# A change to a kernel

A Trainium2 kernel in Tile for eight cores. Each change is traced through the code before it is run; then its result is given, and at the end why.

## The inputs

From the reference program:

~~~python
D_MODEL = 1024
BATCH = 1
SEQ = 512
DEPTH = 2
N_EVEN = (DEPTH + 1) // 2
N_ODD = DEPTH // 2
EPS = 1e-6
GLA_HEADS = 4
GLA_DK = 64
GLA_DV = 128
GLA_RANK = 16
GLA_TAU = 16.0
GLA_CHUNK = 64
GLA_QK = GLA_HEADS * GLA_DK
GLA_V = GLA_HEADS * GLA_DV
SWA_HEADS = 8
SWA_KV_HEADS = 2
SWA_HEAD_DIM = 64
SWA_GROUP = SWA_HEADS // SWA_KV_HEADS
WINDOW = 128
SWA_BLOCK = 128
SWA_Q = SWA_HEADS * SWA_HEAD_DIM
SWA_KV = SWA_KV_HEADS * SWA_HEAD_DIM
N_BUCKETS = 32
MAX_DISTANCE = 128
IN_SPLITS = (GLA_QK, GLA_QK, GLA_V, GLA_V, GLA_RANK, SWA_Q, SWA_KV, SWA_KV)
IN_COLS = GLA_QK + GLA_QK + GLA_V + GLA_V + GLA_RANK + SWA_Q + SWA_KV + SWA_KV
MIX_OUT = GLA_V + SWA_Q
POOL_WINDOWS = (2, 4, 8, 16)
POOL_GROUP = D_MODEL // 4
D_FF = 4 * D_MODEL
kernel_name = "hybrid_gla_swa_pool_adaln"
_drawn_inputs = setup_float32
def setup_float32(seed: int = 0) -> dict:
    key = jax.random.key(0)
    ks = jax.random.split(key, 17)
    f32 = jnp.float32
    nrm = lambda k, s: jax.random.normal(k, s, f32)
    return {
        "x": nrm(ks[0], (BATCH, SEQ, D_MODEL)),
        "c": nrm(ks[1], (BATCH, D_MODEL)),
        "norm_w": 1.0 + 0.05 * nrm(ks[2], (DEPTH, 2, D_MODEL)),
        "ada_w": nrm(ks[3], (DEPTH, 2, D_MODEL, 3 * D_MODEL)) * (0.5 * D_MODEL ** -0.5),
        "ada_b": 0.01 * nrm(ks[4], (DEPTH, 2, 3 * D_MODEL)),
        "attn_w_in": nrm(ks[5], (N_EVEN, D_MODEL, IN_COLS)) * D_MODEL ** -0.5,
        "gla_w_gate": nrm(ks[6], (N_EVEN, GLA_RANK, GLA_QK)) * GLA_RANK ** -0.5,
        "gla_b_gate": 0.1 * nrm(ks[7], (N_EVEN, GLA_QK)),
        "gla_norm_w": 1.0 + 0.05 * nrm(ks[8], (N_EVEN, GLA_DV)),
        "attn_sinks": 0.5 * nrm(ks[9], (N_EVEN, SWA_HEADS)),
        "attn_w_out": nrm(ks[10], (N_EVEN, MIX_OUT, D_MODEL)) * MIX_OUT ** -0.5,
        "rel_bias": 0.5 * nrm(ks[11], (N_BUCKETS, SWA_HEADS)),
        "pool_w": nrm(ks[12], (N_ODD, 4, POOL_GROUP, POOL_GROUP)) * POOL_GROUP ** -0.5,
        "pool_scale": 1.0 + 0.1 * nrm(ks[13], (N_ODD, D_MODEL)),
        "mlp_w1": nrm(ks[14], (DEPTH, D_MODEL, D_FF)) * D_MODEL ** -0.5,
        "mlp_w2": nrm(ks[15], (DEPTH, D_FF, D_MODEL)) * D_FF ** -0.5,
        "final_norm_w": 1.0 + 0.05 * nrm(ks[16], (D_MODEL,)),
    }
def setup_float32(seed=0):
    import zlib
    import numpy as np
    out = dict(_drawn_inputs(seed))
    spreads = {}
    factors = {'gla_b_gate': 7.136,
     'gla_norm_w': 7.063,
     'attn_sinks': 8.0,
     'rel_bias': 2.931,
     'pool_scale': 3.237}
    for name, (base, spread) in spreads.items():
        noise = np.random.default_rng([zlib.crc32(name.encode()), seed]).standard_normal(out[name].shape)
        drawn = base * np.exp(spread * noise) if base else spread * noise
        out[name] = __import__('jax').numpy.asarray(drawn.astype(out[name].dtype))
    for name, factor in factors.items():
        out[name] = (out[name] * factor).astype(out[name].dtype)
    return out
def setup_inputs():
    return {k: jnp.asarray(v).astype(jnp.bfloat16) for k, v in setup_float32(0).items()}
~~~

## The kernel

This version passes the check below.

~~~python
import numpy as np
import ml_dtypes
import concourse.bass as bass
from concourse import mybir
A = mybir.AluOpType
AF = mybir.ActivationFunctionType
AX = mybir.AxisListType
BF = mybir.dt.bfloat16
F32 = mybir.dt.float32
U16 = mybir.dt.uint16
ALL = [list(range(8))]
EIGHT = ("core_a", "core_b", "hbm")
NH = 2
T = 256
NB = 2
NCH = 4
TS = 32
HALO = 16
W = TS + HALO
EPS = 1e-6
NEG = -1e30
def input_shard_spec():
    return {
        "ada_w": (None, None, None, EIGHT),
        "ada_b": (None, None, EIGHT),
        "attn_sinks": (None, EIGHT),
        "rel_bias": (None, EIGHT),
        "attn_w_out": (None, None, EIGHT),
        "mlp_w1": (None, None, EIGHT),
        "mlp_w2": (None, EIGHT, None),
    }
def _t5_bucket(dist):
    d = np.maximum(dist, 1).astype(np.float64)
    large = 16 + (np.log(d / 16) / np.log(128 / 16) * 16).astype(np.int32)
    large = np.minimum(large, 31)
    return np.where(dist < 16, dist, large).astype(np.int32)
def _tables():
    tab = np.zeros((128, 712), np.float32)
    idn, oh, msk = tab[:, 0:128], tab[0:33, 128:512], tab[:, 512:712]
    idn[:] = np.eye(128)
    msk[:, 192:200] = (np.arange(8)[None, :] == np.arange(128)[:, None] // 16)
    j = np.arange(128)[:, None] % 64
    msk[:, 0:64] = (np.arange(64)[None, :] >= j)
    msk[:, 64:192] = np.eye(128)[::-1]
    m = np.arange(384)
    dist = 255 - m
    ok = (dist >= 0) & (dist < 128)
    bk = _t5_bucket(np.maximum(dist, 0))
    oh[0:32] = (bk[None, :] == np.arange(32)[:, None]) & ok[None, :]
    oh[32] = np.where(ok, 0.0, NEG)
    cnt = np.ones((8 * NH, 8 * TS), np.float32)
    for hf in range(NH):
        for r in range(8):
            t = hf * T + r * TS + np.arange(TS)
            for c in range(8):
                w = 2 << (c // 2)
                cnt[hf * 8 + r, c * TS:(c + 1) * TS] = -1.0 / np.minimum(t + 1, w)
    b = ml_dtypes.bfloat16
    return tab.astype(b), cnt.astype(b)
def kernel(tc, ins, outs):
    nc = tc.nc
    out = outs[0]
    pid = nc.partition_id()
    V, S, G, PE, SP = nc.vector, nc.scalar, nc.gpsimd, nc.tensor, nc.sync
    tab_np, cnt_np = _tables()
    tab_d = nc.inline_tensor(tab_np, name="const_tab")
    cnt_d = nc.inline_tensor(cnt_np, name="cnt_tab")
    ET = mybir.EngineType
    with tc.manual_schedule(engines={ET.PE, ET.Activation, ET.DVE}), \
            tc.sbuf_pool(name="sb", bufs=1) as sb, tc.sbuf_pool(name="wk", bufs=2) as wk, \
            tc.psum_pool(name="pa", bufs=2) as pa, tc.psum_pool(name="ps", bufs=6) as ps:
        def bank(shape, dt=F32, name="bank"):
            return ps.tile(shape, dt, name=name, tag="bank")
        def accb(shape, name):
            return pa.tile(shape, F32, name=name, tag="acc")
        def tl(shape, dt, name, tag=None):
            return sb.tile(shape, dt, name=name, tag=tag or name)
        share = {"L1": "lg", "rs1": "og", "x4": "pr", "fin": "osq", "xq4": "xq", "x3b": "U"}
        def wt(shape, dt, name):
            return wk.tile(shape, dt, name=name, tag=share.get(name, name))
        def after(inst, dep):
            if dep is not None:
                tc.add_manual_dep(inst.ins, dep.ins.name, mybir.DependencyInfo(mybir.DependencyClass.Sync, mybir.DependencyReason.DATA), reason="pace")
            return inst
        def ld(dst, src, dep=None, q=None):
            return after((q or SP).dma_start(out=dst, in_=src), dep)
        def col(ap):
            return ap.rearrange("(p o) -> p o", o=1)
        S.preload_act_table_set("natural_log_exp_and_others")
        c_sb = tl([128, 8], BF, "c_sb")
        ld(c_sb[:], ins["c"][0, :].rearrange("(p k) -> p k", p=128))
        tab = tl([128, 712], BF, "tab")
        ident, oh, msk = tab[:, 0:128], tab[0:33, 128:512], tab[:, 512:712]
        h64 = (pid // 2) * 64
        wg = tl([128, 64], BF, "wg")
        ld(wg[:], ins["gla_w_gate"][0, :, bass.ds(h64, 64)].unsqueeze(0).to_broadcast([8, 16, 64]), q=S)
        vec = tl([44, 128], BF, "vec")
        ld(vec[32:44, :], ins["ada_b"].rearrange("l s (j p) -> (l s j) p", p=128), q=S)
        ld(vec[0:32, :], ins["norm_w"].rearrange("l s (k p) -> (l s k) p", p=128), q=S)
        xs = tl([128, 4, 1024], BF, "xs", "bigA")
        xv = ins["x"][0].rearrange("(n p) d -> p n d", p=128)
        ld(xs[:, 0:2], xv[:, 0:2])
        ada0 = tl([128, 8, 384], BF, "ada0", "ada0")
        ld(ada0[:], ins["ada_w"][0, 0].rearrange("(p k) n -> p k n", p=128))
        ld(tab[:], tab_d[:, :])
        wv = ins["attn_w_in"][0].rearrange("(k p) n -> p k n", p=128)
        h64 = (pid // 2) * 64
        wlr = tl([128, 8, 16], BF, "wlr")
        ld(wlr[:], wv[:, :, 1536:1552])
        Win = tl([128, 8, 9, 64], BF, "Win", "bigD")
        for n in (2, 3):
            ld(xs[:, n], xv[:, n])
        rel = tl([33, 1], BF, "rel")
        V.memset(rel[32:33, :], 1.0)
        ld(rel[0:32, :], ins["rel_bias"][:, :], q=S)
        mask = msk[:, 0:64].bitcast(U16)
        flip = msk[:, 64:192]
        bd = tl([128, 8, 64], BF, "bd")
        G.tensor_tensor(out=bd[:], in0=wg[:].unsqueeze(1).to_broadcast([128, 8, 64]), in1=msk[:, 192:200].unsqueeze(2).to_broadcast([128, 8, 64]), op=A.mult)
        bg = tl([128, 1], BF, "bg")
        V.memset(bg[:], 0.0)
        ld(bg[0:64, :], col(ins["gla_b_gate"][0, bass.ds(h64, 64)]), q=G)
        epst = tl([128, 1], F32, "epst")
        V.memset(epst[:], EPS)
        ones1 = tl([128, 128], BF, "ones1")
        V.memset(ones1[:], 1.0)
        ones_dv = tl([128, 128], BF, "ones_dv")
        V.memset(ones_dv[:], 1.0 / 128)
        ones_d = tl([128, 128], BF, "ones_d")
        V.memset(ones_d[:], 1.0 / 1024)
        reset = tl([64, 512], F32, "reset")
        V.memset(reset[:], 1.0)
        V.memset(reset[:].rearrange("p (n c) -> p n c", c=64)[:, :, 0:1], 0.0)
        zero = tl([128, 128], BF, "zero")
        V.memset(zero[:], 0.0)
        bandA = tl([128, 2, 256], BF, "bandA")
        V.memset(bandA[:, 0, 0:128], NEG)
        def warm(n, early=False):
            wb = bank([128, 512], name="warm")
            for _ in range(n):
                if early:
                    PE.matmul(wb[:], lhsT=ones1[:], rhs=ones1[:].unsqueeze(1).to_broadcast([128, 4, 128]), start=True, stop=True)
                else:
                    PE.matmul(wb[:], lhsT=ident, rhs=tab[:, 0:512], start=True, stop=True)
        def allgather(dst, src, pat, stream):
            with tc.collective(replica_groups=ALL, shared_outs=[dst], sems=1, stream=stream) as cc:
                n = cc.remote_dma_broadcast_einops(dst, src, remote_sem=cc.sems[0], repeat=pat)
                cc.wait_inc(cc.sems[0], n, acquire=[dst])
        ce = tl([128, 8], F32, "ce")
        S.activation(out=ce[:], in_=c_sb[:], func=AF.Exp, scale=-1.0)
        cd = tl([128, 8], F32, "cd")
        V.tensor_scalar(out=cd[:], in0=ce[:], scalar1=1.0, scalar2=None, op0=A.add)
        V.reciprocal(out=cd[:], in_=cd[:])
        sc = tl([128, 8], BF, "sc")
        V.tensor_tensor(out=sc[:], in0=cd[:], in1=c_sb[:], op=A.mult)
        vecT = None
        def load_vecT():
            nonlocal vecT
            vecT_p = bank([128, 44], BF, "vecT_p")
            PE.transpose(vecT_p[:], vec[:], ident[0:44, 0:44])
            vecT = tl([128, 60], F32, "vecT")
            V.tensor_copy(vecT[:, 0:44], vecT_p[:])
        mods = [None] * 4
        Avec = [None] * 4
        ada123 = tl([128, 3, 8, 384], BF, "ada123", "ada123")
        ada = [ada0[:]] + [ada123[:, i] for i in range(3)]
        def gemv(idx, name, now=True):
            n = len(idx)
            p = accb([128, 3 * n], "gemv_p") if False else bank([128, 3 * n], F32, "gemv_p")
            for a, i in enumerate(idx):
                for j in range(3):
                    for k in range(8):
                        PE.matmul(p[:, 3 * a + j:3 * a + j + 1], lhsT=ada[i][:, k, j * 128:(j + 1) * 128],
                                  rhs=sc[:, k:k + 1], start=(k == 0), stop=(k == 7))
            snd = tl([128, 3 * n], F32, "snd" + name)
            rcv = tl([128, 8, 3 * n], F32, "rcv" + name)
            def send():
                dep = V.tensor_tensor(out=snd[:], in0=p[:], in1=vecT[:, 32 + 3 * idx[0]:32 + 3 * idx[0] + 3 * n], op=A.add)
                allgather(rcv[:], snd[:], "R p f -> S p R f", "m")
                return dep
            def finish():
                for a, i in enumerate(idx):
                    m = tl([128, 24], F32, f"mod{i}")
                    V.tensor_copy(m[:].rearrange("p (r j) -> p r j", j=3), rcv[:, :, 3 * a:3 * a + 3])
                    mods[i] = m
                    av = tl([128, 8], F32, f"A{i}")
                    V.scalar_tensor_tensor(out=av[:], in0=m[:, 8:16], scalar=1.0, in1=vecT[:, 8 * i:8 * i + 8], op0=A.add, op1=A.mult)
                    Avec[i] = av
            return (send() if now else send), finish
        ssq = tl([128, 4], F32, "ssq")
        rst0 = tl([128, 4], F32, "rst0")
        bst = tl([128, 2, 2, 6], F32, "bst")
        lst0 = tl([128, 4], F32, "lst0")
        xn = tl([128, 4, 1024], BF, "xn", "bigB")
        xT = [None] * 2
        warm(8, True)
        ext = tl([1, 384], BF, "ext")
        band_ld = lambda: ld(bandA[:, 1, :], bass.AP(ext.tensor, ext[:].offset, [list(ext[:].ap[0]), [1, 128], [1, 256]]), q=G)
        def stats_dve(n2, q):
            b = (1, 2)[n2]
            V.bn_stats(out=bst[:, n2, q, :], in_=xs[:, b, q * 512:(q + 1) * 512])
            if q == 1:
                mv = tl([128, 2], F32, f"mv{n2}")
                V.bn_aggr(out=mv[:], in_=bst[:, n2])
                V.scalar_tensor_tensor(out=ssq[:, b:b + 1], in0=mv[:, 0:1], scalar=mv[:, 0:1], in1=mv[:, 1:2], op0=A.mult, op1=A.add)
        def stats_act(n2):
            a = (0, 3)[n2]
            junk = tl([128, 1024], BF, "junk", "sg")
            S.activation(out=junk[:], in_=xs[:, a, :], func=AF.Square, scale=1.0 / 32, accum_out=ssq[:, a:a + 1])
        def rstd(n2):
            sl = slice(2 * n2, 2 * n2 + 2)
            S.activation(out=lst0[:, sl], in_=ssq[:, sl], func=AF.Ln, bias=epst[:, 0:1])
            S.activation(out=rst0[:, sl], in_=lst0[:, sl], func=AF.Exp, scale=-0.5)
        def norm0(n2, ns=(0, 1)):
            for n in [2 * n2 + i for i in ns]:
                V.tensor_scalar(out=xn[:, n, :], in0=xs[:, n, :], scalar1=rst0[:, n:n + 1], scalar2=None, op0=A.mult)
        def norm(n2, n):
            if xT[n2] is None:
                b0, b1 = [bank([128, 4, 256], BF, "xT_p") for _ in range(2)]
                b2 = bank([128, 1, 256], BF, "xT_p") if n2 == 0 else b1[:, 3:4]
                xT[n2] = [b0[:, k] for k in range(4)] + [b1[:, k] for k in range(3)] + [b2[:, 0]]
            for k in range(8):
                PE.transpose(xT[n2][k][:, (n % 2) * 128:(n % 2) * 128 + 128], xn[:, n, k * 128:(k + 1) * 128], ident)
        def evac(n2, dve, act):
            ts = slice(n2 * T, n2 * T + T)
            for k in dve:
                V.tensor_scalar(out=hT[:, k, ts], in0=xT[n2][k], scalar1=Avec[0][:, k:k + 1], scalar2=mods[0][:, k:k + 1], op0=A.mult, op1=A.add)
            for k in act:
                S.activation(out=hT[:, k, ts], in_=xT[n2][k], func=AF.Identity, scale=Avec[0][:, k:k + 1], bias=mods[0][:, k:k + 1])
        stats_act(0)
        stats_dve(0, 0)
        stats_dve(0, 1)
        rstd(0)
        warm(4, True)
        gemv0, mod0_finish = gemv([0], "a", False)
        load_vecT()
        dep0 = gemv0()
        norm0(0)
        wl_p = bank([128, 128], BF, "wlrT_p")
        PE.transpose(wl_p[:], wlr[:].rearrange("p k r -> p (k r)"), ident)
        ep = bank([1, 384], F32, "ext_p")
        PE.matmul(ep[:], lhsT=rel[:], rhs=oh, start=True, stop=True)
        wlrT = tl([128, 128], BF, "wlrT")
        S.copy(wlrT[:], wl_p[:])
        S.copy(ext[:], ep[:])
        band_ld()
        norm(0, 0)
        wp = bank([128, 8, 64], F32, "wp")
        PE.matmul(wp[:], lhsT=wlrT[:], rhs=bd[:], start=True, stop=True)
        S.copy(Win[:, :, 7, :], wp[:])
        norm(0, 1)
        warm(3)
        oth = pid + 1 - (pid % 2) * 2
        for blk, off in ((8, pid * 64 + 1024), (2, h64 + 256), (3, (pid // 4) * 64 + 2064), (0, h64), (1, pid * 64 + 1552),
                         (4, oth * 64 + 512), (5, pid * 64 + 512), (6, (pid // 4) * 64 + 2192)):
            ld(Win[:, :, blk, :], wv[:, :, bass.ds(off, 64)], dep0)
        gnw = tl([128, 1], BF, "gnw")
        ld(gnw[64:128, :], col(ins["gla_norm_w"][0, bass.ds((pid % 2) * 64, 64)]), q=G)
        sink = tl([128, 1], BF, "sink")
        ld(sink[:], ins["attn_sinks"][0:1, 0:1].to_broadcast([128, 1]), q=G)
        vec2 = tl([16, 128], BF, "vec2")
        ld(vec2[0:8, :], ins["final_norm_w"].rearrange("(k p) -> k p", p=128), q=G)
        ld(vec2[8:16, :], ins["pool_scale"][0].rearrange("(k p) -> k p", p=128), q=G)
        wout = tl([128, 8, 128], BF, "wout")
        wov = ins["attn_w_out"][0]
        def ld_ada(i, dep):
            ld(ada[i], ins["ada_w"][i // 2, i % 2].rearrange("(p k) n -> p k n", p=128), dep)
        w1 = [tl([128, 8, 512], BF, f"w1_{l}") for l in range(2)]
        w2 = [tl([128, 4, 1024], BF, f"w2_{l}") for l in range(2)]
        def ld_w1(l, dep, ks=range(8)):
            k = slice(ks[0], ks[-1] + 1)
            ld(w1[l][:, k, :], ins["mlp_w1"][l].rearrange("(k p) n -> p k n", p=128)[:, k, :], dep)
        def ld_w2(l, dep, ms=range(4)):
            m = slice(ms[0], ms[-1] + 1)
            ld(w2[l][:, m, :], ins["mlp_w2"][l].rearrange("(m p) n -> p m n", p=128)[:, m, :], dep)
        ld_ada(1, dep0)
        ld(wout[64:128, :, :], wov[0:512, :].rearrange("(r p) n -> p r n", p=64), dep0)
        ld(wout[0:64, :, :], wov[512:1024, :].rearrange("(r p) n -> p r n", p=64), dep0)
        ld_w1(0, dep0)
        pw = tl([128, 4, 2, 256], BF, "pw")
        ic = tl([128, NH, 8, TS], BF, "ic")
        xo = tl([128, 4, 128], BF, "xo")
        G.tensor_copy(xo[:], xs[:, :, bass.ds(pid * 128, 128)])
        hT = tl([128, 8, 512], BF, "hT", "bigC")
        mod0_finish()
        stats_dve(1, 0)
        evac(0, (0, 1, 2, 3, 7), (4, 5, 6))
        stats_act(1)
        stats_dve(1, 1)
        bgf = tl([128, 1], F32, "bgf")
        G.tensor_copy(bgf[:], bg[:])
        G.tensor_copy(bandA[:, 0, 128:256], bandA[:, 1, 128:256])
        skT = tl([128, 128 + 512], BF, "skT")
        Vt = tl([128, 4, 192], BF, "Vt")
        Z = tl([64, 8, 128], F32, "Zst", "Z")
        stb = tl([64, 8, 128], BF, "stbt", "stb")
        aT = tl([128, 4, 128], BF, "aT")
        G.memset(aT[:], 0.0)
        XT1 = tl([128, 8, HALO + 512], BF, "XT1")
        G.memset(XT1[:, :, 0:HALO], 0.0)
        Uall = tl([128, NH, 8, T], BF, "Uall", "bigE")
        xres = tl([128, 512], BF, "xres")
        gnf = tl([128, 1], F32, "gnf")
        sinkf = tl([128, 1], F32, "sinkf")
        G.tensor_copy(sinkf[:], sink[:])
        G.tensor_copy(gnf[64:128, :], gnw[64:128, :])
        sps = [accb([128, 2, 256], "s_p") for _ in range(2)]
        ab = tl([128, 512], F32, "abt", "ab")
        mn = tl([128, 512], F32, "mn")
        ls = tl([128, 512], F32, "ls")
        sq = tl([128, 512], BF, "sq")
        bs, eb, enb = tl([64, 512], F32, "bs"), tl([64, 512], F32, "eb"), tl([64, 512], F32, "enb")
        qt, kt = tl([64, 512], BF, "qt"), tl([64, 512], BF, "kt")
        qtd = tl([64, 512], BF, "qtd")
        sg = tl([128, 512], F32, "sg", "sg")
        gsl = tl([128, 512], F32, "gsl")
        p3s, p2s, p1s = [None] * 2, [None] * 2, [None] * 2
        hs = [slice(h * T, h * T + T) for h in range(2)]
        order = ((0, 4, 1, 5, 2, 6, 3, 7), (0, 4, 1, 5, 2, 6, 3, 7))
        def proj(ps_, h, i, part=(0, 8)):
            if part[0] == 0:
                ps_[h] = bank([128, T], name="proj")
            for a in range(*part):
                k = order[h][a]
                PE.matmul(ps_[h][:], lhsT=Win[:, k, i:i + 2, :], rhs=hT[:, k, hs[h]], start=(a == 0), stop=(a == 7))
        def gate1(h):
            t, p = hs[h], p3s[h]
            S.activation(out=ab[:, t], in_=p[:], func=AF.Abs, bias=bgf[:, 0:1])
            S.activation(out=ab[:, t], in_=ab[:, t], func=AF.Exp, scale=-1.0)
            V.tensor_scalar(out=mn[:, t], in0=p[:], scalar1=bgf[:, 0:1], scalar2=0.0, op0=A.add, op1=A.min)
        def gate1b(h):
            S.activation(out=gsl[64:128, hs[h]], in_=p3s[h][64:128, :], func=AF.Copy, scale=gnf[64:128, 0:1])
        def gate2(h):
            t = hs[h]
            S.activation(out=ab[:, t], in_=ab[:, t], func=AF.Ln, bias=1.0)
            V.tensor_tensor(out=ls[:, t], in0=mn[:, t], in1=ab[:, t], op=A.subtract)
        def gate3(h):
            t = hs[h]
            S.activation(out=sg[64:128, t], in_=ls[64:128, t], func=AF.Exp)
            G.tensor_tensor(out=gsl[64:128, t], in0=gsl[64:128, t], in1=sg[64:128, t], op=A.mult)
        def keys(h):
            S.copy(skT[64:128, 128 + h * T:128 + h * T + T], p2s[h][64:128, :])
        def queries(h):
            S.activation(out=sq[64:128, hs[h]], in_=p1s[h][64:128, :], func=AF.Copy, scale=0.125)
        def scan(h):
            t = slice(h * T, h * T + T)
            V.tensor_tensor_scan(out=bs[:, t], data0=reset[:, t], data1=ls[0:64, t], initial=0.0, op0=A.mult, op1=A.add)
        def exps(h):
            t = slice(h * T, h * T + T)
            S.activation(out=enb[:, t], in_=bs[:, t], func=AF.Exp, scale=-1.0 / 16)
            S.activation(out=eb[:, t], in_=bs[:, t], func=AF.Exp, scale=1.0 / 16)
        def mk_k(h):
            t = slice(h * T, h * T + T)
            V.tensor_tensor(out=kt[:, t], in0=p2s[h][0:64, :], in1=enb[:, t], op=A.mult)
        def mk_q(h):
            t = slice(h * T, h * T + T)
            V.scalar_tensor_tensor(out=qt[:, t], in0=p1s[h][0:64, :], scalar=0.125, in1=eb[:, t], op0=A.mult, op1=A.mult)
            decayed(h)
        def decayed(h):
            n0 = 4 * h + (h == 0)
            n = 4 * h + 4 - n0
            v = lambda t_, o: t_[:, (n0 + o) * 64:(n0 + o + n) * 64].rearrange("p (n c) -> p n c", c=64)
            G.tensor_tensor(out=v(qtd, 0), in0=v(qt, 0), in1=v(eb, -1)[:, :, 63:64].to_broadcast([64, n, 64]), op=A.mult)
        def values(b, act=True):
            pv = bank([128, 192], name="pv")
            for k in range(8):
                PE.matmul(pv[:], lhsT=hT[:, k, b * 128:(b + 1) * 128], rhs=Win[:, k, 4:7, :], start=(k == 0), stop=(k == 7))
            if act:
                S.copy(Vt[:, b, :], pv[:])
            else:
                return lambda: V.tensor_copy(Vt[:, b, :], pv[:])
        pr, pT, mx, nm, sm, se, den, U, dsb, apb, opb = ([None] * 2 for _ in range(11))
        def scores(h):
            sp_ = sps[h]
            for j in range(2):
                b = 2 * h + j
                lq = sq[64:128, b * 128:(b + 1) * 128]
                if b == 0:
                    PE.matmul(sp_[:, j, 128:256], lhsT=lq, rhs=skT[64:128, 128:256], start=False, stop=False)
                else:
                    PE.matmul(sp_[:, j, :], lhsT=lq, rhs=skT[64:128, b * 128:b * 128 + 256], start=False, stop=(j == 1))
        def smax(h):
            mx[h], nm[h], sm[h], se[h] = (wt([128, 2], F32, n) for n in ("mx", "nm", "sm", "se"))
            V.tensor_reduce(out=mx[h][:], in_=sps[h][:], axis=AX.X, op=A.max)
        def smax2(h):
            V.tensor_scalar(out=nm[h][:], in0=mx[h][:], scalar1=sinkf[:, 0:1], scalar2=-1.0, op0=A.max, op1=A.mult)
        def soft(h, js=range(2)):
            if js[0] == 0:
                pr[h] = wt([128, 2, 256], BF, "pr")
            for j in js:
                S.activation(out=pr[h][:, j, :], in_=sps[h][:, j, :], func=AF.Exp, bias=nm[h][:, j:j + 1], accum_out=sm[h][:, j:j + 1])
            if js[-1] == 1:
                S.activation(out=se[h][:], in_=nm[h][:], func=AF.Exp, bias=sinkf[:, 0:1])
        def soft2(h):
            den[h] = wt([128, 2], F32, "den")
            V.tensor_tensor(out=den[h][:], in0=sm[h][:], in1=se[h][:], op=A.add)
            V.reciprocal(out=den[h][:], in_=den[h][:])
            for j in range(2):
                V.tensor_scalar(out=pr[h][:, j, :], in0=pr[h][:, j, :], scalar1=den[h][:, j:j + 1], scalar2=None, op0=A.mult)
        tps = [None] * 2
        def soft3(h, now=True):
            tp = tps[h] = bank([128, 4, 128], BF, "pT_p")
            for j in range(4):
                PE.transpose(tp[:, j, :], pr[h][:, j // 2, (j % 2) * 128:(j % 2) * 128 + 128], ident)
            if now:
                soft3b(h)
        def soft3b(h):
            pT[h] = wt([128, 4, 128], BF, "pT")
            (V.tensor_copy if h == 0 else S.copy)(pT[h][:], tps[h][:])
        def swa_out(h):
            U[h] = wt([128, T], BF, "U")
            swo = bank([64, T], name="swo")
            for j in range(2):
                b = 2 * h + j
                o_ = swo[:, j * 128:(j + 1) * 128]
                if b > 0:
                    PE.matmul(o_, lhsT=Vt[:, b - 1, 128:192], rhs=pT[h][:, 2 * j, :], start=True, stop=False)
                PE.matmul(o_, lhsT=Vt[:, b, 128:192], rhs=pT[h][:, 2 * j + 1, :], start=(b == 0), stop=True)
            S.copy(U[h][0:64, :], swo[:])
        def warm_abk(n):
            for _ in range(n):
                PE.matmul(abk[0][:].rearrange("p a c -> p (a c)"), lhsT=ident, rhs=tab[:, 0:384], start=True, stop=True)
        ken, abk, obs, ogs, lgs = ([None] * 2 for _ in range(5))
        def k_tr(h):
            kTp = bank([128, 2, 64], BF, "kTp")
            for j in range(2):
                b = 2 * h + j
                PE.transpose(kTp[:, j, :], kt[:, b * 128:(b + 1) * 128], ident[0:64, 0:64])
            ken[h] = wt([128, 2, 64], BF, "ken")
            V.tensor_copy(ken[h][:], kTp[:])
        def a_mm(h):
            abk[h] = bank([128, 6, 64], name="a_p")
            apb[h] = abk[h][:, 0:2, :]
            for n in range(4):
                pp = (n % 2) * 64
                cs = slice(h * T + n * 64, h * T + (n + 1) * 64)
                PE.matmul(apb[h][pp:pp + 64, n // 2, :], lhsT=kt[:, cs], rhs=qt[:, cs], start=True, stop=True)
        def ds_mm(h, js=range(2)):
            if js[0] == 0:
                dso = bank([64, 2, 128], name="ds_p")
                dsb[h] = (abk[h][0:64, 2:6, :].rearrange("p (a b) c -> p a (b c)", a=2), dso)
            for j in js:
                b = 2 * h + j
                for o in range(2):
                    PE.matmul(dsb[h][o][:, j, :], lhsT=ken[h][64 * o:64 * o + 64, j, :], rhs=Vt[64 * o:64 * o + 64, b, 0:128], start=True, stop=True)
        def state(g):
            if g == 7:
                return
            h, n = g // 4, g % 4
            d = dsb[h][n % 2][:, n // 2, :]
            if g == 0:
                V.tensor_copy(Z[:, 0, :], d)
            else:
                V.scalar_tensor_tensor(out=Z[:, g, :], in0=Z[:, g - 1, :], scalar=eb[:, g * 64 - 1:g * 64], in1=d, op0=A.mult, op1=A.add)
            G.tensor_copy(stb[:, g + 1, :], Z[:, g, :])
        def amask(h, i):
            pp = 64 * i
            V.copy_predicated(aT[pp:pp + 64, 2 * h:2 * h + 2, pp:pp + 64], mask[pp:pp + 64, :].unsqueeze(1).to_broadcast([64, 2, 64]), apb[h][pp:pp + 64])
        def o_mm(h, now=True):
            obs[h] = bank([128, T], name="o_p")
            op = obs[h][:]
            for j in range(2):
                b = 2 * h + j
                PE.matmul(op[:, j * 128:(j + 1) * 128], lhsT=Vt[:, b, 0:128], rhs=aT[:, b, :], start=True, stop=False)
                for i in range(2):
                    n = 2 * b + i
                    if n > 0:
                        PE.matmul(op[:, j * 128 + i * 64:j * 128 + (i + 1) * 64], lhsT=stb[:, n, :], rhs=qtd[:, n * 64:(n + 1) * 64], start=False, stop=(i == 1))
            def square():
                osq = wt([128, T], BF, "osq")
                S.activation(out=osq[:], in_=op, func=AF.Square)
                return osq
            return square() if now else square
        def o_gate(h):
            ogs[h] = wt([128, T], F32, "og")
            V.tensor_tensor(out=ogs[h][64:128, :], in0=obs[h][64:128, :], in1=gsl[64:128, h * T:h * T + T], op=A.mult)
        def o_rstd(h, osq):
            mb = bank([128, T], name="oms_p")
            PE.matmul(mb[:], lhsT=ones_dv[:], rhs=osq[:], start=True, stop=True)
            lg = lgs[h] = wt([128, T], F32, "lg")
            S.activation(out=lg[64:128, :], in_=mb[64:128, :], func=AF.Ln, bias=epst[64:128, 0:1])
            S.activation(out=lg[64:128, :], in_=lg[64:128, :], func=AF.Exp, scale=-0.5)
        def o_send(h):
            pace = V.tensor_tensor(out=U[h][64:128, :], in0=ogs[h][64:128, :], in1=lgs[h][64:128, :], op=A.mult)
            allgather(Uall[:, h], U[h][:], "R p f -> S p R f", h)
            return pace
        proj(p3s, 0, 7)
        gate1(0)
        proj(p2s, 0, 2)
        gate2(0)
        scan(0)
        proj(p1s, 0, 0)
        keys(0)
        rstd(1)
        queries(0)
        norm0(1, (0,))
        exps(0)
        PE.matmul(sps[0][:], lhsT=flip, rhs=bandA[:], start=True, stop=False)
        PE.matmul(sps[1][:], lhsT=flip, rhs=bandA[:, 1:2, :].to_broadcast([128, 2, 256]), start=True, stop=False)
        mk_k(0)
        mk_q(0)
        values(0)
        k_tr(0)
        scores(0)
        smax(0)
        smax2(0)
        a_mm(0)
        gate1b(0)
        values(1)
        norm0(1, (1,))
        ds_mm(0)
        norm(1, 2)
        gemv1, mod1_finish = gemv([1], "b", False)
        state(0)
        amask(0, 0)
        state(1)
        soft(0)
        amask(0, 1)
        state(2)
        gemv1()
        gate3(0)
        norm(1, 3)
        soft2(0)
        evac(1, (0,), (4,))
        q0 = o_mm(0)
        warm_abk(1)
        soft3(0)
        warm_abk(1)
        evac(1, (1,), (5,))
        o_rstd(0, q0)
        o_gate(0)
        evac(1, (2,), ())
        swa_out(0)
        pace = o_send(0)
        evac(1, (3,), (6, 7))
        ld_ada(2, pace)
        tpo = bank([128, 512], BF, "xo_p")
        for n in range(4):
            PE.transpose(tpo[:, n * 128:(n + 1) * 128], xo[:, n, :], ident)
        mod1_finish()
        state(3)
        warm_abk(2)
        proj(p3s, 1, 7)
        S.copy(xres[:], tpo[:])
        gown = tl([128, 1], F32, "gown")
        G.tensor_copy(gown[:], mods[0][:, bass.ds(pid + 16, 1)])
        def run(g):
            for _ in g:
                pass
        rall = tl([8, 512], BF, "rall")
        yo = [None] * 2
        def out_mm(h):
            y = yo[h] = bank([128, T], name="y_p")
            for r in range(8):
                PE.matmul(y[:], lhsT=wout[:, r, :], rhs=Uall[:, h, r, :], start=(r == 0), stop=(r == 7))
            return y
        def outproj(h):
            t0 = h * T
            y = yo[h] or out_mm(h)
            xb = wt([128, T], BF, "x1b")
            V.scalar_tensor_tensor(out=xb[:], in0=y[:], scalar=gown[:, 0:1], in1=xres[:, t0:t0 + T], op0=A.mult, op1=A.add)
            xq = wt([128, T], BF, "xq")
            pace = S.activation(out=xq[:], in_=xb[:], func=AF.Square)
            yield pace
            rp = bank([1, T], name="row_p")
            PE.matmul(rp[:], lhsT=ones_d[:, 0:1], rhs=xq[:], start=True, stop=True)
            rw = wt([1, T], BF, "rw")
            pace = S.copy(rw[:], rp[:])
            xdst = XT1[:, :, HALO + t0:HALO + t0 + T]
            rdst = rall[:, t0:t0 + T]
            with tc.collective(replica_groups=ALL, shared_outs=[xdst, rdst], sems=2, stream=h) as cc:
                n0 = cc.remote_dma_broadcast_einops(xdst, xb[:], remote_sem=cc.sems[0], repeat="R p f -> S p R f")
                n1 = cc.remote_dma_broadcast_einops(rdst, rw[:], remote_sem=cc.sems[1], repeat="R p f -> S (R p) f")
                cc.wait_inc(cc.sems[0], n0, acquire=[xdst])
                cc.wait_inc(cc.sems[1], n1, acquire=[rdst])
            yield pace
        sw = [tl([128, 4], F32, f"sw{l}") for l in range(2)]
        def scale_w1(l, ks=range(8), act=False, pool=False):
            i = 2 * l + 1
            for k in ks:
                w = w1[l][:, k, :]
                if pool:
                    G.tensor_tensor(out=w, in0=w, in1=Avec[i][:, k:k + 1].to_broadcast([128, 512]), op=A.mult)
                elif act or (l == 1 and k >= 6):
                    S.activation(out=w, in_=w, func=AF.Copy, scale=Avec[i][:, k:k + 1])
                else:
                    V.tensor_scalar(out=w, in0=w, scalar1=Avec[i][:, k:k + 1], scalar2=None, op0=A.mult)
        def shift_col(l):
            sh = tl([128, 8], BF, f"shb{l}")
            V.tensor_copy(sh[:], mods[2 * l + 1][:, 0:8])
            return sh
        def shift_mm(l, sh):
            cp = bank([128, 4], name="sw_p")
            for m in range(4):
                for k in range(8):
                    i = PE.matmul(cp[:, m:m + 1], lhsT=w1[l][:, k, m * 128:(m + 1) * 128], rhs=sh[:, k:k + 1], start=(k == 0), stop=(k == 7))
                    if k == m == 0:
                        first_mm[l] = i
            return lambda: V.tensor_copy(sw[l][:], cp[:])
        pwp = tl([128, 4, 2, 256], BF, "pwp", "Z")
        pgate = tl([128, 8], BF, "pgate")
        def pgate_col():
            V.tensor_tensor(out=pgate[:], in0=mods[2][:, 16:24], in1=vecT[:, 52:60], op=A.mult)
        def prep_pool0():
            tp_ = bank([8, 128], BF, "pgT_p")
            PE.transpose(tp_[:], pgate[:], ident)
            pgT = tl([8, 128], BF, "pgT")
            S.copy(pgT[:], tp_[:])
            return pgT
        pgb = [None] * 2
        def pool_gate(g2):
            pgb[g2] = bank([128, 2, 256], name="pg_p")
            for c in range(4):
                i = 4 * g2 + c
                PE.matmul(pgb[g2][:, c // 2, (c % 2) * 128:(c % 2) * 128 + 128], lhsT=ident[0:8, i:i + 1].to_broadcast([8, 128]), rhs=dg[:], start=True, stop=True)
        def pool_w(g):
            for k in range(2):
                V.scalar_tensor_tensor(out=pwp[:, g, k, :], in0=pw[:, g, k, :], scalar=Avec[2][:, 2 * g + k:2 * g + k + 1], in1=pgb[g // 2][:, g % 2, :], op0=A.mult, op1=A.mult)
        H = tl([128, NH, 4, T], BF, "H", "ada0")
        P0 = tl([128, NH, 2, 8, 4, W], BF, "P0", "bigD")
        S0 = tl([128, NH, 2, 8, 4, W], BF, "S0", "bigE")
        XT3 = tl([128, NH, 2, 8, 4, TS], BF, "XT3", "bigC")
        RSB = tl([128, NH, 8, TS], F32, "RSB")
        P1 = tl([128, NH, 4, 8, 2, TS], BF, "P1", "bigA")
        S1 = tl([128, NH, 4, 8, 2, TS], BF, "S1", "bigB")
        OG = tl([128, NH, 8, 256], BF, "OG", "ada123")
        X = [None] * 2
        first_mm = [None, None]
        class Mlp:
            def __init__(self, l, h):
                self.l, self.h, self.z_, self.ys = l, h, [None] * 4, [None] * 8
                self.rl = [None] * 4
                t0 = h * T
                if l == 0:
                    self.xr = lambda k: XT1[:, k, HALO + t0:HALO + t0 + T]
                else:
                    self.xr = lambda k: XT3[:, h, k // 4, :, k % 4, :]
                    self.rs = RSB[:, h]
                self.P = (P0 if l == 0 else P1)[:, h]
                self.D = (S0 if l == 0 else S1)[:, h]
            def z(self, *ms, ks=range(8)):
                l, h = self.l, self.h
                for m in ms:
                    if ks[0] == 0:
                        self.z_[m] = bank([128, T], name="z_p")
                    for k in ks:
                        first_mm[l] = PE.matmul(self.z_[m][:], lhsT=w1[l][:, k, m * 128:(m + 1) * 128], rhs=self.xr(k), start=(k == 0), stop=(k == 7))
            def stat(self):
                h = self.h
                msp = bank([128, T], name="ms1_p")
                L = wt([128, T], F32, "L1")
                rs = wt([128, T], F32, "rs1")
                PE.matmul(msp[:], lhsT=ones1[0:8, :], rhs=rall[:, h * T:h * T + T], start=True, stop=True)
                S.activation(out=L[:], in_=msp[:], func=AF.Ln, bias=epst[:, 0:1])
                S.activation(out=rs[:], in_=L[:], func=AF.Exp, scale=-0.5)
                self.rs = rs[:].rearrange("p (s t) -> p s t", t=TS)
            def sq(self, *ms):
                for m in ms:
                    S.activation(out=H[:, self.h, m, :], in_=self.rl[m][:], func=AF.Square)
            def ev(self, *ms, act=True):
                for m in ms:
                    z = self.z_[m]
                    st = lambda a: a.rearrange("p (s t) -> p s t", t=TS)
                    zn = wt([128, T], BF, "zn")
                    V.tensor_tensor(out=st(zn[:]), in0=st(z[:]), in1=self.rs, op=A.mult)
                    rl = self.rl[m] = wt([128, T], BF, "rl")
                    V.tensor_scalar(out=rl[:], in0=zn[:], scalar1=sw[self.l][:, m:m + 1], scalar2=0.0, op0=A.add, op1=A.max)
                    if act:
                        self.sq(m)
            def ymm(self, cs, ms):
                for c in cs:
                    if self.ys[c] is None:
                        self.ys[c] = bank([128, T], name="y_p")
                    for m in ms:
                        first_mm[self.l] = PE.matmul(self.ys[c][:], lhsT=w2[self.l][:, m, c * 128:(c + 1) * 128], rhs=H[:, self.h, m, :], start=(m == 0), stop=(m == 3))
            def y(self, *c2s):
                l, h, P = self.l, self.h, self.P
                o = HALO if l == 0 else 0
                gate = mods[2 * l + 1]
                for c2 in c2s:
                    if l == 0 and c2 == 0:
                        if h == 0:
                            G.memset(P[:, :, 0, :, 0:HALO], 0.0)
                        else:
                            G.tensor_copy(P[:, :, 0, :, 0:HALO], P0[:, 0, :, 7, :, TS:W])
                    if c2 == 0:
                        self.ymm(range(2), range(3))
                        self.ymm(range(2), (3,))
                    elif self.ys[2 * c2] is None:
                        self.ymm((2 * c2, 2 * c2 + 1), range(4))
                    for j in range(2):
                        c = 2 * c2 + j
                        yv = self.ys[c][:].rearrange("p (s t) -> p s t", t=TS)
                        Pc = P[:, c // 4, :, c % 4, o:o + TS] if l == 0 else P[:, c // 2, :, c % 2, :]
                        if j == 0:
                            V.tensor_scalar(out=Pc, in0=yv, scalar1=gate[:, 16 + c:17 + c], scalar2=None, op0=A.mult)
                        else:
                            S.activation(out=Pc, in_=yv, func=AF.Copy, scale=gate[:, 16 + c:17 + c])
                    if l == 0 and c2 % 2 == 1:
                        g = c2 // 2
                        (G if g == 0 else V).tensor_copy(P[:, g, 1:8, :, 0:HALO], P[:, g, 0:7, :, TS:W])
            def send(self):
                P, D, h = self.P, self.D, self.h
                n = 2 if self.l == 0 else 4
                dst = [D[:, g] for g in range(n)]
                with tc.collective(replica_groups=ALL, shared_outs=dst, sems=n, stream=h) as cc:
                    ns = [cc.remote_dma_broadcast_einops(dst[g], P[:, g], remote_sem=cc.sems[g], rearrange="R p S c t -> S p R c t") for g in range(n)]
                    for g in range(n):
                        cc.wait_inc(cc.sems[g], ns[g], acquire=[dst[g]])
        def mixer(h):
            t0 = h * T
            xw = wt([128, 8, W], BF, "xw")
            G.tensor_copy(xw[:], XT1[:, :, bass.ds(pid * TS + t0, W)])
            xq = wt([128, 8, W], BF, "xq2")
            x2 = tl([128, 8, TS], F32, f"x2_{h}")
            gs = [slice(4 * g, 4 * g + 4) for g in range(2)]
            xp = [accb([128, 4, W], "X") for _ in range(2)]
            for g in range(2):
                PE.matmul(xp[g][:], lhsT=ident, rhs=xw[:, gs[g]], start=True, stop=False)
                for r in range(8):
                    PE.matmul(xp[g][:], lhsT=ident, rhs=S0[:, h, g, r], start=False, stop=(r == 7))
                S.activation(out=xq[:, gs[g]], in_=xp[g][:], func=AF.Square)
                yield
            msp = bank([128, W], name="ms2_p")
            for c in range(8):
                PE.matmul(msp[:], lhsT=ones_d[:], rhs=xq[:, c, :], start=(c == 0), stop=(c == 7))
            L = wt([128, W], F32, "L2")
            S.activation(out=L[:], in_=msp[:], func=AF.Ln, bias=epst[:, 0:1])
            rs = wt([128, W], F32, "rs2")
            S.activation(out=rs[:], in_=L[:], func=AF.Exp, scale=-0.5)
            xh = wt([128, 8, W], BF, "xh")
            for g in (1, 0):
                V.tensor_tensor(out=xh[:, gs[g]], in0=xp[g][:], in1=rs[:].unsqueeze(1).to_broadcast([128, 4, W]), op=A.mult)
            for g in (1, 0):
                S.copy(x2[:, gs[g]], xp[g][:, :, HALO:W])
            yield
            yp = [bank([128, 4, TS], name="yp") for _ in range(2)]
            def pool_mm(g, src, last):
                for c in range(4 * g, 4 * g + 4):
                    for k in range(2):
                        PE.matmul(yp[g][:, c % 4, :], lhsT=pwp[:, c // 2, k, (c % 2) * 128:(c % 2) * 128 + 128], rhs=src(2 * (c // 2) + k),
                                  start=False, stop=(last and k == 1 and c % 4 == 3))
            for g in range(2):
                PE.matmul(yp[g][:], lhsT=zero[:], rhs=ident, start=True, stop=False)
                pool_mm(g, lambda k: xh[:, k, HALO:W], False)
            fin = wt([128, 8, TS], BF, "fin")
            t2, t4, t8 = wt([128, 6, W], BF, "t2"), wt([128, 4, W], BF, "t4"), wt([128, 2, W], BF, "t8")
            add = lambda o_, a, b: V.tensor_tensor(out=o_, in0=a, in1=b, op=A.add)
            add(t2[:, :, 1:W], xh[:, 2:8, 1:W], xh[:, 2:8, 0:W - 1])
            add(fin[:, 0:2], xh[:, 0:2, HALO:W], xh[:, 0:2, HALO - 1:W - 1])
            add(t4[:, :, 3:W], t2[:, 2:6, 3:W], t2[:, 2:6, 1:W - 2])
            add(fin[:, 2:4], t2[:, 0:2, HALO:W], t2[:, 0:2, HALO - 2:W - 2])
            add(t8[:, :, 7:W], t4[:, 2:4, 7:W], t4[:, 2:4, 3:W - 4])
            add(fin[:, 4:6], t4[:, 0:2, HALO:W], t4[:, 0:2, HALO - 4:W - 4])
            plb = wt([128, 8, TS], BF, "plb")
            V.tensor_tensor(out=plb[:, 0:4], in0=fin[:, 0:4], in1=ic[:, h, 0:4], op=A.mult)
            add(fin[:, 6:8], t8[:, :, HALO:W], t8[:, :, HALO - 8:W - 8])
            V.tensor_tensor(out=plb[:, 4:8], in0=fin[:, 4:8], in1=ic[:, h, 4:8], op=A.mult)
            yield
            x3 = tl([128, 8, TS], F32, f"x3_{h}")
            X[h] = x3
            x3b = wt([128, 8, TS], BF, "x3b")
            xq3 = wt([128, 8, TS], BF, "xq3")
            for g in range(2):
                pool_mm(g, lambda k: plb[:, k, :], True)
            for g in range(2):
                V.tensor_tensor(out=x3b[:, gs[g]], in0=x2[:, gs[g]], in1=yp[g][:], op=A.subtract)
                S.activation(out=xq3[:, gs[g]], in_=x3b[:, gs[g]], func=AF.Square)
            yield
            m3 = bank([128, TS], name="ms3_p")
            for c in range(8):
                PE.matmul(m3[:], lhsT=ones_d[:], rhs=xq3[:, c, :], start=(c == 0), stop=(c == 7))
            L3 = wt([128, TS], F32, "L3")
            S.activation(out=L3[:], in_=m3[:], func=AF.Ln, bias=epst[:, 0:1])
            r3 = wt([128, TS], F32, "r3")
            S.activation(out=r3[:], in_=L3[:], func=AF.Exp, scale=-0.5)
            dst = [XT3[:, h, 0], XT3[:, h, 1], RSB[:, h]]
            src = [x3b[:, gs[0]], x3b[:, gs[1]], r3[:]]
            pat = ["R p c t -> S p R c t"] * 2 + ["R p f -> S p R f"]
            with tc.collective(replica_groups=ALL, shared_outs=dst, sems=3, stream=h) as cc:
                ns = [cc.remote_dma_broadcast_einops(dst[i], src[i], remote_sem=cc.sems[i], repeat=pat[i]) for i in range(3)]
                for i in range(3):
                    cc.wait_inc(cc.sems[i], ns[i], acquire=[dst[i]])
            yield
            for g in range(2):
                V.tensor_tensor(out=x3[:, gs[g]], in0=x2[:, gs[g]], in1=yp[g][:], op=A.subtract)
            yield
        def final(h):
            fs = [accb([128, 4, TS], "F") for _ in range(2)]
            x4 = wt([128, 8, TS], F32, "x4")
            xq = wt([128, 8, TS], BF, "xq4")
            xf = wt([128, 8, TS], BF, "xf4")
            for g in range(2):
                gg = slice(4 * g, 4 * g + 4)
                for q in range(2):
                    for r in range(8):
                        PE.matmul(fs[g][:, 2 * q:2 * q + 2], lhsT=ident, rhs=S1[:, h, 2 * g + q, r], start=(r == 0), stop=(r == 7))
                V.tensor_tensor(out=x4[:, gg], in0=fs[g][:], in1=X[h][:, gg], op=A.add)
                S.activation(out=xq[:, gg], in_=x4[:, gg], func=AF.Square)
                V.tensor_tensor(out=xf[:, gg], in0=x4[:, gg], in1=vecT[:, 44 + 4 * g:48 + 4 * g].unsqueeze(2).to_broadcast([128, 4, TS]), op=A.mult)
                yield
            tp = bank([128, 2, 128], BF, "ot_p")
            for j in range(4):
                for i in range(2):
                    PE.transpose(tp[32 * j:32 * j + 32, i, :], xf[:, 2 * j + i, :], ident)
            m4 = bank([128, 1], name="ms4_p")
            for j in range(4):
                for c in range(8):
                    PE.matmul(m4[32 * j:32 * j + 32, :], lhsT=xq[:, c, :], rhs=ones_d[:, 0:1], start=(c == 0), stop=(c == 7))
            L4 = wt([128, 1], F32, "L4")
            S.activation(out=L4[:], in_=m4[:], func=AF.Ln, bias=epst[:, 0:1])
            S.activation(out=L4[:], in_=L4[:], func=AF.Exp, scale=-0.5)
            ot = wt([128, 256], BF, "ot")
            V.tensor_scalar(out=ot[:], in0=tp[:].rearrange("p a b -> p (a b)"), scalar1=L4[:, 0:1], scalar2=None, op0=A.mult)
            np_ = 1 + h
            ps_ = [slice(128 // np_ * q, 128 // np_ * (q + 1)) for q in range(np_)]
            dst = [OG[p_, h] for p_ in ps_]
            with tc.collective(replica_groups=ALL, shared_outs=dst, sems=np_, stream=h) as cc:
                ns = [cc.remote_dma_broadcast_einops(dst[q], ot[ps_[q], :], remote_sem=cc.sems[q], repeat="R p f -> S p R f") for q in range(np_)]
                for q in range(np_):
                    cc.wait_inc(cc.sems[q], ns[q], acquire=[dst[q]])
            yield
            for j in range(4):
                (SP if j % 2 == 0 or h == 0 else S).dma_start(
                    out=out[0, h * T:(h + 1) * T, j * 256:(j + 1) * 256].rearrange("(r p) d -> p r d", p=TS), in_=OG[32 * j:32 * j + 32, h])
            yield
        m0A, m0B, m1A, m1B = Mlp(0, 0), Mlp(0, 1), Mlp(1, 0), Mlp(1, 1)
        xA, xB, fA, fB = mixer(0), mixer(1), final(0), final(1)
        sh0 = shift_col(0)
        o0, o1 = outproj(0), outproj(1)
        gate1(1)
        proj(p2s, 1, 2)
        gate2(1)
        scan(1)
        out_mm(0)
        keys(1)
        exps(1)
        next(o0)
        sw0_copy = shift_mm(0, sh0)
        sw0_copy()
        scale_w1(0, (5, 6), pool=True)
        scale_w1(0, range(0, 2))
        pace = [i for i in o0][-1]
        ld_w2(0, pace)
        for hf in range(NH):
            ld(ic[:, hf].rearrange("p c t -> p (c t)"), cnt_d[bass.ds(pid + hf * 8, 1), :].to_broadcast([128, 8 * TS]), pace)
        ld_ada(3, pace)
        scale_w1(0, (7,), True)
        proj(p1s, 1, 0)
        queries(1)
        mk_k(1)
        mk_q(1)
        values(2)
        k_tr(1)
        scores(1)
        smax(1)
        smax2(1)
        values(3)
        a_mm(1)
        ds_mm(1)
        gate1b(1)
        soft(1)
        scale_w1(0, range(2, 5))
        m0A.z(0)
        m0A.stat()
        m0A.z(1, ks=range(0, 4))
        state(4)
        amask(1, 0)
        state(5)
        amask(1, 1)
        state(6)
        gate3(1)
        soft2(1)
        soft3(1)
        q1 = o_mm(1)
        m0A.z(1, ks=range(4, 8))
        m0A.ev(0, act=False)
        o_gate(1)
        o_rstd(1, q1)
        swa_out(1)
        m0A.ev(1, act=False)
        pace = o_send(1)
        ld(pw[:], ins["pool_w"][0].rearrange("g (k p) n -> p g k n", p=128), pace)
        m0A.sq(0, 1)
        m0A.z(2)
        m0A.ev(2)
        m0A.z(3)
        m0A.ev(3)
        gemv23, mod23_finish = gemv([2, 3], "c", False)
        gemv23()
        vecT2_p = bank([128, 16], BF, "vecT2_p")
        PE.transpose(vecT2_p[:], vec2[:], ident[0:16, 0:16])
        V.tensor_copy(vecT[:, 44:60], vecT2_p[:])
        m0A.y(0)
        next(o1)
        m0A.y(1)
        pace = [i for i in o1][-1]
        ld_w1(1, pace, range(0, 4))
        mod23_finish()
        sh1 = shift_col(1)
        pgate_col()
        m0A.y(2)
        dg = prep_pool0()
        m0A.y(3)
        m0A.send()
        pool_gate(0)
        pool_w(0)
        pool_gate(1)
        m0B.stat()
        m0B.z(0)
        m0B.ev(0)
        m0B.z(1)
        ld_w1(1, first_mm[0], range(4, 8))
        m0B.ev(1)
        pool_w(1)
        m0B.z(2)
        ld_w2(1, first_mm[0])
        m0B.ev(2)
        m0B.z(3)
        m0B.ev(3)
        pool_w(2)
        pool_w(3)
        next(xA)
        next(xA)
        m0B.y(0)
        next(xA)
        sw1_copy = shift_mm(1, sh1)
        sw1_copy()
        scale_w1(1, range(3))
        m0B.y(1)
        m0B.ymm((4, 5), range(4))
        next(xA)
        m0B.y(2)
        next(xA)
        scale_w1(1, range(3, 6))
        m0B.y(3)
        m0B.send()
        next(xA)
        next(xA)
        scale_w1(1, range(6, 8))
        next(xB)
        m1A.z(0)
        m1A.ev(0)
        m1A.z(1)
        next(xB)
        m1A.ev(1)
        m1A.z(2)
        next(xB)
        m1A.ev(2)
        m1A.z(3)
        m1A.ev(3)
        next(xB)
        m1A.y(0)
        next(xB)
        m1A.y(1)
        next(xB)
        m1A.y(2, 3)
        next(xB)
        m1A.send()
        for m in range(4):
            m1B.z(m)
            m1B.ev(m)
        next(fA)
        m1B.y(0)
        next(fA)
        m1B.y(1)
        run(fA)
        m1B.y(2, 3)
        m1B.send()
        next(fB)
        warm(4)
        run(fB)
~~~

## The check

Each version is built for the chip and then run in the instruction-level simulator with its race detector on. The run must end, and the outputs must be finite and agree with the reference within bounds. A version can fail by a data race, a semaphore race, a deadlock, NaN or inf, wrong values, a read of memory that it has not written, or a refusal by the build. The simulator fills memory that was never written with NaN and refuses most reads of bytes that still belong to an earlier tile. Tile gives a tile its slot at its first write; tiles of one tag take their slots in the order in which the code first writes them, while other ready work may be reordered; a deadlock over slots is found when the kernel is built. The race detector takes semaphore waits and drains, with what follows from them, as order. Queue order serves between TensorE's matmuls and transposes, except in the row-tile case below; on another engine it does not order a compute instruction's write after an earlier compute instruction's read, whatever the distance. It also counts as data races, when nothing orders them, two engines on one PSUM bank and 32-partition quadrant, reads included; two matmuls from different row tiles of one tiling mode into one bank and quadrant; and two Pool instructions in which different Q7 cores both read or both write the same 16 partitions, the cores being counted from each operand's start partition. A wait on an engine's compute instruction covers its earlier compute instructions. Most reads of SBUF or PSUM bytes last written under another tensor's name are refused, padding included.

## Change 1, to the kernel above

~~~diff
--- before.py
+++ after.py
@@ -419,7 +419,7 @@
             S.copy(U[h][0:64, :], swo[:])
         def warm_abk(n):
             for _ in range(n):
-                PE.matmul(abk[0][:].rearrange("p a c -> p (a c)"), lhsT=ident, rhs=tab[:, 0:384], start=True, stop=True)
+                PE.matmul(sps[0][:].rearrange("p a c -> p (a c)"), lhsT=ident, rhs=tab[:, 0:512], start=True, stop=True)
         ken, abk, obs, ogs, lgs = ([None] * 2 for _ in range(5))
         def k_tr(h):
             kTp = bank([128, 2, 64], BF, "kTp")
@@ -525,7 +525,6 @@
         q0 = o_mm(0)
         warm_abk(1)
         soft3(0)
-        warm_abk(1)
         evac(1, (1,), (5,))
         o_rstd(0, q0)
         o_gate(0)
@@ -838,29 +837,31 @@
         next(o0)
         sw0_copy = shift_mm(0, sh0)
         sw0_copy()
-        scale_w1(0, (5, 6), pool=True)
-        scale_w1(0, range(0, 2))
+        scale_w1(0, (5, 6, 7), pool=True)
+        mk_k(1)
+        scale_w1(0, range(0, 1))
+        proj(p1s, 1, 0)
+        queries(1)
+        k_tr(1)
+        mk_q(1)
+        scores(1)
+        smax(1)
+        smax2(1)
+        values(2)
         pace = [i for i in o0][-1]
         ld_w2(0, pace)
         for hf in range(NH):
             ld(ic[:, hf].rearrange("p c t -> p (c t)"), cnt_d[bass.ds(pid + hf * 8, 1), :].to_broadcast([128, 8 * TS]), pace)
         ld_ada(3, pace)
-        scale_w1(0, (7,), True)
-        proj(p1s, 1, 0)
-        queries(1)
-        mk_k(1)
-        mk_q(1)
-        values(2)
-        k_tr(1)
-        scores(1)
-        smax(1)
-        smax2(1)
-        values(3)
+        soft(1)
+        gate1b(1)
+        gate3(1)
+        scale_w1(0, range(1, 3))
+        vt3 = values(3, False)
+        vt3()
         a_mm(1)
         ds_mm(1)
-        gate1b(1)
-        soft(1)
-        scale_w1(0, range(2, 5))
+        scale_w1(0, range(3, 5))
         m0A.z(0)
         m0A.stat()
         m0A.z(1, ks=range(0, 4))
@@ -869,7 +870,6 @@
         state(5)
         amask(1, 1)
         state(6)
-        gate3(1)
         soft2(1)
         soft3(1)
         q1 = o_mm(1)
~~~

### Trace

Step 1. The diff, hunk by hunk.
- Hunk 1: `warm_abk` writes `sps[0]` (pool `pa`, tag "acc") with 512 columns from `tab[:, 0:512]`, instead of `abk[0]` (tag "bank") with 384.
- Hunk 2: one `warm_abk(1)` after `soft3(0)` goes.
- Hunk 3: w1[0] row 7 is scaled by Pool, not ScalarE. `mk_k(1)`, `proj(p1s, 1, 0)`, `queries(1)`, `k_tr(1)`, `mk_q(1)`, `scores(1)`, `smax`, `smax2` and `values(2)` move ahead of the rest of `o0`. After the loads, `soft(1)`, `gate1b(1)`, `gate3(1)` come before `values(3, False)`, whose copy is now on VectorE. The row ranges become 0:1, 1:3, 3:5.
- Hunk 4: `gate3(1)` leaves its place after `state(6)`.

Step 2. Is the new warm matmul legal? `sps[0]` is `accb([128, 2, 256])`: 512 fp32, 2048 bytes, exactly one bank. `"p a c -> p (a c)"` gives [128, 512], and `tab[:, 0:512]` is [128, 512] bf16, lying in SBUF. The Trainium skill's PSUM page limits one matmul output to one bank; 512 columns meet it. `tab` is [128, 712] and loaded whole by `ld(tab[:], tab_d[:, :])`. The values are the identity, one-hot rows and -1e30, all finite, so no NaN arises.

Step 3. Does the warm destroy scores still needed? Readers of `sps[0]` are `smax(0)` (`in_=sps[h][:]`) and `soft(0)` (the Exp with `accum_out`). Both stand before `q0 = o_mm(0)`; the first `warm_abk(1)` stands after it. Later steps read `pr[0]`, `sm[0]`, `se[0]`, not `sps[0]`. The tile dependency makes the PE write wait for the ScalarE read, which also covers the bank conflict. `soft(0)` waits only for `smax2(0)`, so that wait ends.

Step 4. Does `start=True` in `sps[0]` disturb the group open in `sps[1]`? `sps[1]` received its bias with `start=True, stop=False` before `mk_k(0)`, and `scores(1)` adds to it with `start=False` after both warm calls. The PSUM page says the clear covers the bank of the output only. The two "s_p" tiles are both live in a pool of two slots, so they sit in two banks. The bias in `sps[1]` survives.

Step 5. Who next takes the "acc" slots? `xp` in `mixer(0)` writes `accb(..., "X")` after `pool_w(3)`, well after `warm_abk(2)` and `soft(1)`. Two tiles, two slots, both released by then. Meanwhile `abk[0]` loses its warm accesses and is freed after `amask(0, 1)` and `state(2)`, earlier than before. No bank is held longer by this hunk.

Step 6. Is each w1[0] row scaled once, after the unscaled read and before use? Pool: 5, 6, 7. VectorE: 0; then 1, 2; then 3, 4. Eight rows, each once. `shift_mm(0, sh0)` reads the unscaled rows earlier in the code, so the in-place writes wait for PE. `m0A.z(0)` follows `scale_w1(0, range(3, 5))`. Row 7 on Pool has SBUF operands only: `w` [128, 512] and `Avec[1][:, 7:8]` broadcast, written by `mod1_finish()`. Legal.

Step 7. Moved h = 1 reads, in the new order. `mk_k(1)` needs `p2s[1]` and `enb[:, 256:512]`; `proj(p2s, 1, 2)` and `exps(1)` precede. `k_tr(1)` reads `kt` columns 256:512, all written by `mk_k(1)`. `queries(1)` and `mk_q(1)` follow `proj(p1s, 1, 0)`. `scores(1)` reads `skT` columns 256:512 and 384:640; `keys(0)` wrote 128:384 and `keys(1)` wrote 384:640. The `decayed(1)` inside `mk_q(1)` reads `eb` column 255 (n0 = 4, offset -1), written by `exps(0)`. All writers stand first.

Step 8. `gate3(1)` moved up: does it overtake its inputs? It reads `ls[64:128, 256:512]` from `gate2(1)` and multiplies `gsl`, written by `gate1b(1)` on the line above. Its consumer is `o_gate(1)`, much later. The order inside the pair is right.

Step 9. Pool neighbours of that multiply. `gsl` and `sg` start at partition 64, while the row scaling spans 0 to 127, so cores are counted differently. Do two Pool instructions touch the same bytes from different cores? The scaling touches `w1[0]` and `Avec[1]`; `decayed(1)` touches `qt`, `eb`, `qtd` on partitions 0 to 63; the `stb` copies touch `Z` and `stb`. None touches `gsl` or `sg`. If the detector went by partitions alone, `scale_w1` near `gate3(1)` would be the suspect pair; the printed rule speaks of accesses to the same memory, so some doubt remains here but no shared byte is found.

Step 10. `values(3, False)` returns a lambda; `vt3()` calls it at once, before `ds_mm(1)` and `o_mm(1)` read `Vt[:, 3, :]`. A VectorE read of fp32 PSUM into bf16 SBUF is legal.

Step 11. Bank slots, six of tag "bank". From `proj(p3s, 1, 7)`: p3s[1] is held until `gate1b(1)`. p2s[1] goes at `mk_k(1)`, y at `next(o0)`, sw_p at `sw0_copy()`. At `k_tr(1)` the live tiles are p3s[1], p1s[1], kTp: three. At `values(2)`: p3s[1], pv, perhaps p1s[1]. Then row_p: three at most. `values(3)` comes after `gate1b(1)` in the code, so that slot can be freed. Next come a_p, ds_p, z0, ms1_p, z1, then pT_p; pv is freed by `vt3()` and ms1_p by the Ln. Even with ms1_p counted, pT_p is the sixth, and every release asked for stands earlier in the code. No slot cycle.

Step 12. Cross-engine order. On ScalarE the new sequence is square of xb, `queries(1)`, copy of `Vt[:, 2]`, copy of rw, `soft(1)`, `gate1b(1)`, sigmoid Exp. On VectorE it is `mk_k(1)`, row 0, ken, `mk_q(1)`, smax, smax2, rows 1 and 2, `vt3`. On PE it is proj, kTp, scores, values(2), row_p, values(3), a_mm. Every need points back in the code, so these three fixed queues cannot block each other.

Step 13. Rotating `wk` tags. Order of "pr" is pr[0], pr[1], x4; of "lg" lg[0], L1, lg[1]; of "xq" h0, h1, then xq4. All keep their order, and mx, nm, sm, se, ken are at their second of two slots. The streams of the collectives keep their order as well; `outproj(0)` is merely issued later on every core alike.

Step 14. Weighing. No fault was found on a schedule the code permits. The riskiest new access is the warm write into `sps[0]`; it is closed by `soft(0)` standing before `q0 = o_mm(0)` with a tracked dependency, and by the separate bank of `sps[1]`. The Pool pair of step 9 is the residual doubt. The forecast is that the version passes.

Verdict before the run: it passes the check (chance of passing: 87 in 100).

### Result

The version passed the check.

## Why change 1 passed

A near version read memory that it had not written, or went out of bounds:

~~~text
concourse.bass_interp.WorkerFailure: Worker process crashed during simulation: 1 (exit code 1), 2 (exit code 1), 3 (exit code 1), 4 (exit code 1), 7 (exit code 1), 8 (exit code 1)
Worker 1 raised RuntimeError: Attempt to read data for sbuf tensor gsl_345 (id: 78) accessed memory that's uninitialized
(The other workers' errors are in this exception's `raised`, and on stderr.)
~~~

From that version to this one:

~~~diff
--- before.py
+++ after.py
@@ -855,4 +855,5 @@
         ld_ada(3, pace)
         soft(1)
+        gate1b(1)
         gate3(1)
         scale_w1(0, range(1, 3))
@@ -862,5 +863,4 @@
         ds_mm(1)
         scale_w1(0, range(3, 5))
-        gate1b(1)
         m0A.z(0)
         m0A.stat()
~~~

The change pulls `gate3(1)` far forward, from after `state(6)` to before `values(3, False)`. Its Pool multiply reads and rewrites `gsl[64:128, t]` in place, with `t` being columns 256 to 511 for h = 1. The only writer of those bytes before it is `gate1b(1)`; `gate1b(0)` and `gate3(0)` touch columns 0 to 255 only.

The line that keeps the version right is therefore `gate1b(1)` directly above `gate3(1)`. ScalarE fills `gsl` first, and the tracked read-after-write makes the Pool multiply wait.

The near version left `gate1b(1)` below `scale_w1(0, range(3, 5))`. There the multiply met bytes with no earlier writer, so nothing held it back, and the message names exactly that tensor: `gsl_345`, "memory that's uninitialized". The message does not name the instruction; the printed code leaves only the multiply in `gate3(1)`: `gsl` is read in `gate3` and `o_gate` alone, the h = 0 reads follow `gate1b(0)`, and `o_gate(1)` follows the late `gate1b(1)`. The rule that decides is the check's refusal of reads of unwritten memory, together with the code's own order.

Another changed access, the warm matmul into `sps[0]`, comes after the last reader `soft(0)`, and its clear stays within its own bank, as the Trainium skill's PSUM page states.

On a chip. No chip run of this version is shown, and a pass in the simulator leaves that open.

The trace in hindsight. Step 8 decided it: it names `gate1b(1)` "on the line above" as the writer of `gsl`, which is the line the near version lacked at that place.

Step 11 is false in "Then row_p: three at most". p3s[1] is held until `gate1b(1)`, which stands later; p1s[1] may still await `mk_q(1)`, kTp the copy to `ken` that VectorE makes before it, and pv its copy. With row_p that makes up to five. Five of six slots still leaves the step's conclusion standing.

Step 5 is false in "No bank is held longer by this hunk". The bank of `sps[0]` was free after `soft(0)` and is now held until `warm_abk(2)`. The next "acc" tile, `xp` in `mixer(0)`, is written much later, so nothing waits on it.

Step 9 is false in saying that the printed rule speaks of "the same memory": the check's text names the same 16 partitions. The pass shows only that the simulator reported no such pair in this version. No step rested on left-out lines.

To carry over. When a block that multiplies a buffer in place is moved earlier, check that the write which first fills those same columns moves ahead of it too; a writer for the other half does not count.
